# A change to a kernel

A Trainium2 kernel in Tile. Each change is traced through the code before it is run; then its result is given, and at the end why.

## The inputs

From the reference program:

~~~python
D_MODEL = 1024
BATCH = 1
SEQ = 512
DEPTH = 1
GRID_W = 64
CTX_LEN = 256
D_MIX = D_MODEL
HEAD_DIM = 64
D_NA = D_MIX // 2
D_RW = D_MIX - D_NA
H_NA = D_NA // HEAD_DIM
H_RW = D_RW // HEAD_DIM
NA_KH = 8
NA_KW = 16
NA_CB = 16
NA_CBW = 2 * NA_CB
RW_LORA_W = 64
RW_LORA_A = 64
RW_LORA_G = 128
N_DIR = 2
D_RW_IN = 3 * D_RW + N_DIR * (RW_LORA_W + RW_LORA_A) + RW_LORA_G
D_IN = 3 * D_NA + D_RW_IN
MOE_GROUPS = 4
MOE_PER_GROUP = 8
N_EXPERTS = MOE_GROUPS * MOE_PER_GROUP
MOE_TOPK = 2
D_EXPERT = 512
ROPE_THETA = 10000.0
NORM_EPS = 1e-6
RW_LN_EPS = 64e-5
NEG = -1e30
kernel_name = 'hymba_natten_rwkv7_hmoe_dit_block'
_drawn_inputs = setup_inputs
def setup_inputs(seed: int = 0) -> dict:
    key = jax.random.key(seed)
    ks = iter(jax.random.split(key, 40))
    f32 = jnp.float32
    nrm = lambda shape, s: jax.random.normal(next(ks), shape, f32) * s
    L, D = DEPTH, D_MODEL
    w0_base = jnp.tile(-6.0 + 5.0 * jnp.linspace(0.0, 1.0, HEAD_DIM, dtype=f32) ** 0.9, H_RW)
    return {
        'x': nrm((BATCH, SEQ, D), 1.0),
        'c': nrm((BATCH, D), 1.0),
        'ctx': nrm((BATCH, CTX_LEN, D), 1.0),
        'c_ctx': nrm((D,), 1.0),
        'w_mod': nrm((L, D, 6 * D), 0.5 * D ** -0.5),
        'b_mod': nrm((L, 6 * D), 0.02),
        'norm1_g': 1.0 + nrm((L, D), 0.02),
        'norm2_g': 1.0 + nrm((L, D), 0.02),
        'w_in': nrm((L, D, D_IN), D ** -0.5),
        'na_q_g': 1.0 + nrm((L, HEAD_DIM), 0.02),
        'na_k_g': 1.0 + nrm((L, HEAD_DIM), 0.02),
        'na_rpb': nrm((L, H_NA, 2 * NA_KH - 1, 2 * NA_KW - 1), 0.2),
        'rw_mu_prev': 0.5 * jax.random.uniform(next(ks), (L, D_RW_IN), f32),
        'rw_mu_next': 0.5 * jax.random.uniform(next(ks), (L, D_RW_IN), f32),
        'rw_w0': w0_base + nrm((L, N_DIR, D_RW), 0.1),
        'rw_w_up': nrm((L, N_DIR, RW_LORA_W, D_RW), 0.1),
        'rw_a0': nrm((L, N_DIR, D_RW), 0.1),
        'rw_a_up': nrm((L, N_DIR, RW_LORA_A, D_RW), RW_LORA_A ** -0.5),
        'rw_g_up': nrm((L, RW_LORA_G, D_RW), RW_LORA_G ** -0.5),
        'rw_k_k': 0.85 + nrm((L, D_RW), 0.02),
        'rw_k_a': 1.0 + nrm((L, D_RW), 0.02),
        'rw_r_k': nrm((L, H_RW, HEAD_DIM), 0.1),
        'rw_ln_g': 1.0 + nrm((L, D_RW), 0.02),
        'rw_ln_b': nrm((L, D_RW), 0.02),
        'w_out': nrm((L, D_MIX, D), D_MIX ** -0.5),
        'moe_wg': nrm((L, D, MOE_GROUPS), D ** -0.5),
        'moe_bg': nrm((L, MOE_GROUPS), 0.01),
        'moe_we': nrm((L, MOE_GROUPS, D, MOE_PER_GROUP), D ** -0.5),
        'moe_be': nrm((L, MOE_GROUPS, MOE_PER_GROUP), 0.01),
        'moe_w1': nrm((L, N_EXPERTS, D, D_EXPERT), D ** -0.5),
        'moe_w3': nrm((L, N_EXPERTS, D, D_EXPERT), D ** -0.5),
        'moe_w2': nrm((L, N_EXPERTS, D_EXPERT, D), D_EXPERT ** -0.5),
    }
def setup_inputs(seed=0):
    import zlib
    import numpy as np
    out = dict(_drawn_inputs(seed))
    spreads = {}
    factors = {'b_mod': 2.728,
     'norm1_g': 7.693,
     'norm2_g': 12.977,
     'na_q_g': 8.0,
     'na_k_g': 22.587,
     'na_rpb': 21.734,
     'rw_w_up': 4.942,
     'rw_a0': 8.0,
     'rw_k_k': 200.0,
     'rw_k_a': 200.0,
     'rw_ln_g': 200.0,
     'rw_ln_b': 200.0,
     'moe_bg': 33.839,
     'moe_be': 38.545}
    for name, (base, spread) in spreads.items():
        noise = np.random.default_rng([zlib.crc32(name.encode()), seed]).standard_normal(out[name].shape)
        drawn = base * np.exp(spread * noise) if base else spread * noise
        out[name] = __import__('jax').numpy.asarray(drawn.astype(out[name].dtype))
    for name, factor in factors.items():
        out[name] = (out[name] * factor).astype(out[name].dtype)
    return out
~~~

## The kernel

This version passes the check below. Parts that the changes do not touch are left out, as marked.

~~~python
import numpy as np
from contextlib import ExitStack
import concourse.bass as bass
import concourse.tile as tile
from concourse import mybir
from concourse._compat import with_exitstack
F32 = mybir.dt.float32
F32R = mybir.dt.float32r
I32 = mybir.dt.int32
BF16 = mybir.dt.bfloat16
AF = mybir.ActivationFunctionType
ALU = mybir.AluOpType
# ... lines 13 to 15 left out
D = 1024
KT = 8
SEQ = 512
CTX = 256
TOK = SEQ + CTX
NEG = -1e30
EPS = 1e-6
# ... lines 23 to 26 left out
def const_pack():
# ... lines 28 to 33 left out
    for k in range(2):
        rows = slice(64 * k, 64 * k + 64)
# ... lines 36 to 79 left out
RW_TILES = ['wd', 'ad'] + [f'{s}{p}' for p in range(4) for s in 'krv'] + ['gd']
RW_COLS = {'wd': 1536, 'ad': 1664, 'gd': 1792}
# ... lines 82 to 116 left out
    o['w_in'] = np.stack([w[:, a:a + 128].reshape(8, 128, 128).transpose(1, 0, 2) for a in cols])
    o['wup'] = np.concatenate([np.asarray(i['rw_w_up'][0]), np.asarray(i['rw_w0'][0])[:, None]], 1)
    o['aup'] = np.asarray(i['rw_a_up'][0]).reshape(128, 512)
    o['gup'] = np.asarray(i['rw_g_up'][0])
    o['lngb'] = np.stack([np.asarray(i['rw_ln_g'][0]), np.asarray(i['rw_ln_b'][0])])
    o['bias'] = bias_layout(np.asarray(i['na_rpb'][0]))
    o['w_out'] = np.asarray(i['w_out'][0])
    we = np.asarray(i['moe_we'][0]).transpose(1, 0, 2).reshape(1024, 32)
    o['wge'] = np.ascontiguousarray(np.concatenate([np.asarray(i['moe_wg'][0]), we], 1).reshape(8, 128, 36).transpose(1, 0, 2))
    o['bge'] = np.concatenate([np.asarray(i['moe_bg'][0]), np.asarray(i['moe_be'][0]).reshape(32)])[None]
    it = np.arange(224)
    o['ovf'] = np.ascontiguousarray(np.broadcast_to(np.stack([it % 32, it // 32 * 64 + 64], 1).astype(np.float32), (128, 224, 2)))
    o['ovi'] = (it % 32).astype(np.int32)[None]
    o['w1'] = np.asarray(i['moe_w1'][0])
    o['w3'] = np.asarray(i['moe_w3'][0])
    o['w2'] = np.asarray(i['moe_w2'][0])
    return {k: np.ascontiguousarray(v) for k, v in o.items()}
# ... lines 134 to 139 stand in the diff
RING = (5, 4)
class K:
    def __init__(s, ctx, tc, A, out, dbg=None):
        s.ctx, s.tc, s.nc, s.A, s.out = ctx, tc, tc.nc, A, out
        s.dbg = dbg or {}
        s.strict, s.filler, s.early = False, None, False
    def dump(s, name, ap):
        if name in s.dbg:
            s.nc.sync.dma_start(s.dbg[name], ap)
    def mm(s, out, l, r, start=True, stop=True):
        i = s.nc.tensor.matmul(out, l, r, start=start, stop=stop)
        return s.tc.keep_in_program_order(i) if s.strict else i
    def tr(s, out, x, ident=None):
        i = s.nc.tensor.transpose(out, x, s.ident if ident is None else ident)
        return s.tc.keep_in_program_order(i) if s.strict else i
    def fill(s, us):
        while us > 0 and s.filler is not None:
            c = next(s.filler, None)
# ... lines 158 to 161 left out
    def ps(s, shape=(128, 512), tag='g', name='pg'):
        pool, bufs = s.banks[tag]
        return pool.tile(list(shape), F32, name=name, tag=tag, bufs=bufs)
    def psum_pool(s, name, **tags):
        es = ExitStack()
        pool = es.enter_context(s.tc.tile_pool(name=name, bufs=1, space=PSUM, reuse_waits="tile"))
        for t, n in tags.items():
            s.banks[t] = (pool, n)
        return es
    def act(s, out, in_, f=AF.Copy, **k):
        return s.nc.scalar.activation(out, in_, f, **k)
    def rsqrt(s, y, v, t):
        ve = s.nc.vector
        ve.tensor_scalar(t.bitcast(I32), v.bitcast(I32), 1, None, op0=ALU.logical_shift_right)
        ve.tensor_scalar(y.bitcast(I32), t.bitcast(I32), -1.0, float(0x5f3759df), op0=ALU.mult, op1=ALU.add)
        for _ in range(3):
            ve.tensor_tensor(t, v, y, ALU.mult)
            ve.scalar_tensor_tensor(t, t, -0.5, y, op0=ALU.mult, op1=ALU.mult)
            ve.scalar_tensor_tensor(y, t, 1.5, y, op0=ALU.add, op1=ALU.mult)
# ... lines 181 to 184 left out
    def run(s):
        tc, nc, ctx = s.tc, s.nc, s.ctx
        L = s.L = ctx.enter_context(tc.tile_pool(name="keep", bufs=1, side="left"))
        s.dram = ctx.enter_context(tc.tile_pool(name="dram", bufs=1, space=DRAM))
        s.banks = {}
        ctx.enter_context(s.psum_pool("psi", ip=2, nt=1, rm=1))
# ... lines 191 to 194 left out
        s.ident = s.cst[:, C_ID:C_ID + 128]
        dt = s.dram.tile
        s.AR = dt([12, 128, 2, 4, 128], F32, name="ARd")
        s.BK = dt([12, 128, 2, 4, 128], F32, name="BKd")
        s.TT = dt([12, 128, 2, 4, 64], F32, name="TTd")
        s.VD = dt([768, 512], F32, name="VDd")
        s.NV = dt([768, 512], F32, name="NVd")
        s.QT = dt([4, 128, 512], F32, name="QTd")
        s.KTd = dt([4, 128, 768], F32, name="KTd")
        s.bonus = L.tile([128, 4, 8], F32, name="bonus")
        s.dec = L.tile([128, 192], F32, name="dec")
        s.gs = L.tile([128, 512], F32, name="gs")
        s.modv = L.tile([128, 16], F32, name="modv")
        s.gate = dt([2, 1024], F32, name="gated")
        s.small_params()
        A = ExitStack()
# ... lines 211 to 217 stand in the diff
        psa.close()
        s.psc = s.psum_pool("psc", ch=2, sp=2)
        s.mix = ExitStack()
        s.scan_and_attention(A)
        s.moe_phase(s.mix)
    def small_params(s):
        nc, L, prm = s.nc, s.L, s.prm
        s.mu0 = L.tile([128, 15], F32, name="mu0")
        nc.vector.tensor_tensor(s.mu0, prm[:, P_MU:P_MU + 15], prm[:, P_MU + 15:P_MU + 30], ALU.add)
        nc.vector.tensor_scalar(s.mu0, s.mu0, -1.0, 1.0, op0=ALU.mult, op1=ALU.add)
        s.qg = L.tile([128, 1], F32, name="qg")
        nc.vector.tensor_scalar(s.qg, prm[:, P_QG:P_QG + 1], 0.125, None, op0=ALU.mult)
        s.a0h = L.tile([128, 12], F32, name="a0h")
        nc.vector.tensor_scalar(s.a0h[:, 0:8], prm[:, P_A0:P_A0 + 8], 0.5, None, op0=ALU.mult)
        nc.vector.tensor_scalar(s.a0h[:, 8:12], prm[:, P_KA:P_KA + 4], 0.5, None, op0=ALU.mult)
        s.scc = L.tile([128, KT, 32], F32, name="scc")
        nc.vector.memset(s.scc, 0.0)
        t = L.tile([128, 16], F32, name="sct")
        cc = prm[:, P_CC:P_CC + 16]
        s.act(t, cc, AF.Tanh, scale=0.5)
        nc.vector.tensor_scalar(t, t, 0.5, 0.5, op0=ALU.mult, op1=ALU.add)
        nc.vector.tensor_tensor(s.scc[:, :, 0:2], t.rearrange("p (k m) -> p k m", m=2), cc.rearrange("p (k m) -> p k m", m=2), ALU.mult)
    def norm1(s):
        tc, nc = s.tc, s.nc
        with tc.tile_pool(name="p0", bufs=1, side="right", reuse_waits="tile") as P0:
            xs = []
            for i in range(6):
                xt = P0.tile([128, 1024], F32, name="xt", bufs=6)
# ... lines 246 to 277 stand in the diff
                mr = P0.tile([128, 512], F32, name="mr", bufs=2)
                s.act(mr, pm)
                pc = s.ps((128, 8), tag='nt', name="pc")
                for q in range(4):
                    s.mm(pc[:, 2 * q:2 * q + 2], mr[:, 128 * q:128 * q + 128], s.cst[:, C_SEL:C_SEL + 2])
                m = mc[:, j]
                for w in range(2):
                    b = P_BM + 8 * w + 2 * j
                    nc.vector.tensor_tensor(m[:, w], pc[:, 4 * w:4 * w + 4].rearrange("p (a b) -> p a b", b=2),
                                            s.prm[:, b:b + 2, None].to_broadcast([128, 2, 2]), ALU.add)
                nc.vector.scalar_tensor_tensor(m[:, 1], m[:, 1], 1.0, s.prm[:, P_N1 + 2 * j:P_N1 + 2 * j + 2, None].to_broadcast([128, 2, 2]),
                                               op0=ALU.add, op1=ALU.mult)
                for k in range(2):
                    kt = 2 * j + k
                    pl, pcx = s.ps(tag='pr', name="ptl"), s.ps((128, 256), tag='nt', name="ptc")
                    for i in range(6):
                        o = pl[:, i * 128:i * 128 + 128] if i < 4 else pcx[:, (i - 4) * 128:(i - 3) * 128]
                        s.tr(o, xs[i][:, kt * 128:kt * 128 + 128])
                    hs = P0.tile([128, TOK], F32, name="hs", bufs=2)
                    for z, (p, a, b) in enumerate(((pl, 0, 512), (pcx, 512, 768))):
                        sc, sh = m[:, 1, k, z:z + 1], m[:, 0, k, z:z + 1]
                        nc.vector.tensor_scalar(hs[:, a:b], p, sc, sh, op0=ALU.mult, op1=ALU.add)
                        s.act(s.hth[kt][:, a:b], p, AF.Identity, scale=sc, bias=sh)
                    nc.vector.tensor_tensor(s.htl[kt], hs, s.hth[kt].bitcast(F32), ALU.subtract)
# ... lines 302 to 304 left out
    def in_half(s, nm, b, tag, bufs):
        nc, PA = s.nc, s.PA
        w = PA.tile([128, 4, 128], F32, name="wraw", bufs=3)
        nc.sync.dma_start(w, s.A['w_in'][TILES.index(nm), :, 4 * b:4 * b + 4])
        wh = PA.tile([128, 4, 128], F32R, name=tag + "hi", bufs=bufs)
        wl = PA.tile([128, 4, 128], F32R, name=tag + "lo", bufs=bufs)
# ... lines 311 to 313 left out
    def in_load(s, nm, tag="w"):
        return [s.in_half(nm, b, "w", 4) for b in range(2)]
    def segs(s, nm):
        return [(0, 512)] + ([(512, 768)] if nm[0] in 'wakv' or nm[1] in 'kv' else [])
    def in_mm(s, nm, hs, tag='ip'):
        for a, b in s.segs(nm):
            pt = s.ps((128, b - a), tag=tag, name="ip")
            for kt in range(KT):
                wh, wl = hs[kt // 4]
                s.split_mm(pt, wh[:, kt % 4], wl[:, kt % 4], s.hth[kt][:, a:b], s.htl[kt][:, a:b], kt == 0, kt == KT - 1)
            yield pt, a, b
    def fill_tile(s, nm, tags, pts, swap=False):
# ... lines 326 to 329 left out
        pts += [(s.ps((128, b - a), tag=g, name="ip"), a, b) for g, (a, b) in zip(tags, segs)]
        for h in range(2):
            wh, wl = s.ahead.pop(0)
            for pt, a, b in (pts[::-1] if swap and h else pts):
                for k in range(4):
                    kt = 4 * h + k
                    s.split_mm(pt, wh[:, k], wl[:, k], s.hth[kt][:, a:b], s.htl[kt][:, a:b], kt == 0, kt == KT - 1)
                    if h == 0 or k < 3 or pt is not pts[0 if swap else -1][0]:
                        yield (b - a) * 3 / 2400
            if s.queue:
                s.ahead.append(s.in_half(*s.queue.pop(0), "f", 2))
# ... lines 341 to 348 left out
    def rwkv_prep(s):
        tc, nc, L, PA = s.tc, s.nc, s.L, s.PA
        with tc.tile_pool(name="pb", bufs=1, side="right", reuse_waits="tile") as PB:
            s.PB = PB
            wd = PB.tile([128, TOK], F32, name="ks", bufs=2)
            for x in s.first['wd']:
                s.shift('wd', wd, *x)
            s.th = []
            for d in range(2):
                t = PB.tile([65, TOK], F32, name=f"th{d}")
                nc.gpsimd.memset(t[64:65, :], 1.0)
                s.act(t[0:64, :], wd[64 * d:64 * d + 64, :], AF.Tanh)
                s.th.append(t)
            s.ad = PB.tile([128, TOK], F32, name="ad")
            for x in s.first['ad']:
                s.shift('ad', s.ad, *x)
            s.rope = PB.tile([128, 2, 512], F32, name="rope")
            nc.sync.dma_start(s.rope, s.A['rope'])
            s.ND = PB.tile([128, 32, 32], F32, name="ND")
            nc.gpsimd.memset(s.ND[:, 24:32, :], 0.0)
            s.ahead = None
            s.filler = s.prep_fill()
            NO = None
            for p in range(4):
                NO = s.rw_pair(p, NO)
            s.fill(SOLVE[0])
            s.solve_pe(3, NO)
            s.fill(1e9)
    def prep_fill(s):
        nc, PA = s.nc, s.PA
        pts = []
        yield from s.fill_tile('gd', ('rm',), pts)
        gd = PA.tile([128, TOK], F32, name="nr", bufs=2)[:, 0:512]
# ... lines 382 to 392 stand in the diff
        nc.vector.stream_shuffle(rot, t[:, 0:512], [(k + 16) % 32 for k in range(32)])
        nc.vector.tensor_tensor(rot, rot, s.rope[:, 1], ALU.mult)
        nc.gpsimd.tensor_tensor(t[:, 0:512], t[:, 0:512], s.rope[:, 0], ALU.mult)
        nc.vector.tensor_tensor(t[:, 0:512], t[:, 0:512], rot, ALU.add)
    def transposed(s, src, tags, name):
        p0, p1 = s.ps(tag=tags[0], name=name + "0"), s.ps((128, 256), tag=tags[-1], name=name + "1")
        for i in range(6):
            s.tr((p0[:, 128 * i:128 * i + 128] if i < 4 else p1[:, 128 * (i - 4):128 * (i - 3)]), src[:, 128 * i:128 * i + 128])
        return p0, p1
    def rw_pair(s, p, NO0):
        nc, PB, prm = s.nc, s.PB, s.prm
        P = s.tc.high_priority(FRONT) if p else ExitStack()
        with P:
            wk, wr = s.in_load(f'k{p}'), s.in_load(f'r{p}')
            k = PB.tile([128, TOK], F32, name="ks", bufs=2)
            for x in s.in_mm(f'k{p}', wk):
                s.shift(f'k{p}', k, *x)
# ... lines 410 to 412 left out
            s.act(sq, k, AF.Square, scale=kkc)
            wv = s.in_load(f'v{p}')
            r = PB.tile([128, 512], F32, name="rs", bufs=1)
# ... lines 416 to 418 left out
            pn = s.ps((128, 12), tag='pr', name="pnk")
# ... lines 420 to 423 left out
            s.rsqrt(sn[:, 0:12], sn[:, 12:24], sn[:, 24:36])
# ... lines 425 to 428 left out
            s.shift(f'v{p}', v, *next(g))
            p0, p1 = s.transposed(rex.rearrange("p a b -> p (a b)"), ('pr',), "pr")
# ... lines 431 to 433 left out
            s.shift(f'v{p}', v, *next(g))
# ... lines 435 to 455 left out
    def values(s, p, v):
        vt = s.PB.tile([128, 6, 128], F32, name="sq", bufs=2)
        p0, p1 = s.transposed(v, ('pr',), "pv")
# ... lines 459 to 461 left out
    def bonus_sums(s, p, r, k):
# ... lines 463 to 465 left out
        pb = s.ps((128, 8), tag='pr', name="pbo")
# ... lines 467 to 469 left out
    def rw_a(s, p, d, hf):
# ... lines 471 to 476 left out
        h = slice(64 * d, 64 * d + 64)
        pq = s.ps((128, 384), tag='pr', name="psg")
        for i in range(3):
            s.mm(pq[:, 128 * i:128 * i + 128], s.th[d][:, 384 * hf + 128 * i:384 * hf + 128 * i + 128], s.wup)
        sig = PB.tile([128, 3, 128], F32, name="sig", bufs=2)
        sf = sig.rearrange("p a b -> p (a b)")
        s.act(sf, pq, AF.Tanh, scale=0.5)
        nc.vector.tensor_scalar(sf, sf, 0.5, 0.5, op0=ALU.mult, op1=ALU.add)
        pa = s.ps((128, 384), tag='pr', name="paf")
        s.mm(pa, s.aup[h, :], s.ad[h, 384 * hf:384 * hf + 384])
        af = PB.tile([128, 384], F32, name="af", bufs=2)
        s.act(af, pa, AF.Tanh, scale=0.5, bias=s.a0h[:, 4 * d + p:4 * d + p + 1])
        return sig, af
    def rw_b(s, p, d, hf, sig, af, k, r, kk):
        nc, PB = s.nc, s.PB
        ein, eex = (slice(1, 65), slice(0, 64)) if d == 0 else (slice(0, 64), slice(1, 65))
        c3 = lambda t: t.rearrange("p (c t) -> p c t", t=64)
        f2 = lambda t: t.rearrange("p c a t -> p c (a t)")
        tk, c0 = slice(384 * hf, 384 * hf + 384), 6 * hf
        pe = s.ps((128, 390), tag='pr', name="pce")
# ... lines 497 to 502 left out
        q = 48 * d + 4 * c0 + p
        nc.gpsimd.tensor_copy(s.dec[:, q:q + 24].rearrange("p (c x) -> p c x", x=4)[:, :, 0], Ep[:, :, 64 if d == 0 else 0])
        AR = PB.tile([128, 6, 2, 64], F32, name="AR", bufs=2)
        BK = PB.tile([128, 6, 2, 64], F32, name="BK", bufs=3)
        b1 = PB.tile([128, 384], F32, name="b1", bufs=1)
        nc.vector.scalar_tensor_tensor(b1, af, 1.0, kk[:, tk], op0=ALU.add, op1=ALU.mult)
        nc.vector.tensor_scalar(af, af, -1.0, s.a0h[:, 8 + p:9 + p], op0=ALU.add, op1=ALU.mult)
        nc.vector.scalar_tensor_tensor(AR[:, :, 0, :], c3(kk[:, tk]), -1.0, Ep[:, :, eex], op0=ALU.mult, op1=ALU.mult)
        nc.vector.scalar_tensor_tensor(BK[:, :, 0, :], c3(b1), 0.5, Em[:, :, ein], op0=ALU.mult, op1=ALU.mult)
        nc.vector.scalar_tensor_tensor(af, af, 1.0, k[:, tk], op0=ALU.add, op1=ALU.mult)
        nc.gpsimd.tensor_tensor(BK[:, :, 1, :], c3(af), Em[:, :, ein], ALU.mult)
        nl = 6 if hf == 0 else 2
        nc.gpsimd.tensor_tensor(AR[:, 0:nl, 1, :], c3(r[:, 384 * hf:384 * hf + 64 * nl]), Ep[:, 0:nl, ein], ALU.mult)
        for a, b in s.runs(d, c0, c0 + 6):
            w = 128 if a < 8 else 64
            nc.sync.dma_start(s.at(s.AR, d, a, b)[:, :, d, p, 0:w].rearrange("c p f -> p c f"), f2(AR[:, a - c0:b - c0])[:, :, 0:w])
        for a, b in s.runs(d, c0, c0 + 6, d):
            nc.sync.dma_start(s.at(s.BK, d, a, b)[:, :, d, p].rearrange("c p f -> p c f"), f2(BK[:, a - c0:b - c0]))
        return AR, BK
# ... lines 522 to 528 stand in the diff
                rr, o = slice(64 * (q // 2), 64 * (q // 2) + 64), 32 * (q % 2)
                rhs = y[rr, c, 0, 32:64][:, None, :].to_broadcast([64, 2, 32]) if o else y[rr, c, 0, :]
                s.mm(pg[32 * q:32 * q + 32, 64 * c:64 * c + 64], x[rr, c, 0, o:o + 32], rhs)
        p3 = pg.rearrange("p (c t) -> p c t", t=64)
        u = slice(12 * d + c0, 12 * d + c0 + 6)
        nc.vector.tensor_tensor(s.ND[:, u, :], p3[:, :, 0:32], s.cst[:, None, C_G32:C_G32 + 32].to_broadcast([128, 6, 32]), ALU.mult)
        s.act(NO[:, u, :], p3[:, :, 32:64])
    def solve(s, p, NO):
        nc, PB = s.nc, s.PB
        M = PB.tile([128, 32, 32], F32, name="Mc")
        nc.vector.transpose(M, s.ND.rearrange("p u t -> p t u"))
        T = PB.tile([128, 32, 32], F32, name="Tc")
        s.act(T, M)
        nc.gpsimd.memset(T.rearrange("p a b -> p (a b)")[:, 0:1024:33], 1.0)
        for j in range(1, 31):
            n = 31 - j
            tmp = PB.tile([128, 256], F32, name="tmp", bufs=1)[:, :n * j].rearrange("p (a b) -> p a b", b=j)
# ... lines 546 to 552 left out
        TT = PB.tile([128, 24, 64], F32, name="TT")
        for q in range(4):
            rr, o = slice(32 * q, 32 * q + 32), 32 * (q % 2)
            for d in range(2):
                u = slice(12 * d, 12 * d + 12)
                src = (Tn if d else Ta)[rr, u]
                if q < 2:
                    s.act(TT[rr, u, o:o + 32], src)
                else:
                    nc.gpsimd.tensor_copy(TT[rr, u, o:o + 32], src)
                if q % 2 != d:
                    nc.gpsimd.memset(TT[rr, u, 32 - o:64 - o], 0.0)
        s.sol = Ta, Tn, TT
    def solve_pe(s, p, NO):
        nc, PB = s.nc, s.PB
        Ta, Tn, TT = s.sol
        P1 = PB.tile([128, 24, 32], F32, name="P1", tag="Tc")
# ... lines 570 to 583 stand in the diff
                    l, r = (Ta, P1) if d else (P1, Ta)
                    s.mm(pq2[ro[h], 32 * k:32 * k + 32], l[hi[h], u], r[hi[h], u])
            for h in range(2):
                s.act(TT[ro[h], 12 * d:12 * d + 12, (0 if d else 32):(32 if d else 64)],
                      pq2[ro[h], :].rearrange("p (u c) -> p u c", c=32))
            s.fill(SOLVE[1])
        for d in range(2):
            for a, b in s.runs(d, 0, 12, d):
                nc.sync.dma_start(s.at(s.TT, d, a, b)[:, :, d, p].rearrange("c p f -> p c f"), TT[:, 12 * d + a:12 * d + b])
    def runs(s, d, a, b, whole=False):
        return [(a, b)] if whole or not a < 8 < b else [(a, 8), (8, b)]
    def at(s, t, d, a, b):
        if d == 0:
            j = (a + 4) % 12
            return t[j:j + b - a]
        lo, hi = 12 - b, 12 - a
        return t[lo:hi][::-1]
    def na_prep(s, p):
        k, q, v = [f'n{x}{p}' for x in 'kqv']
        pk, pq, pv = [], [], []
        yield from s.fill_tile(k, ('rm', 'fq'), pk, True)
        kk = s.na_square('k', pk)
        yield 0.16
        yield from s.fill_tile(q, ('fq',), pq)
        qq = s.na_square('q', pq)
        yield 0.2
        s.na_sums('k', kk)
        yield 0.4
        n = 0
        for c in s.fill_tile(v, ('rm', 'fq'), pv):
            yield c
            n += 1
            if n == 5:
                yield s.na_norm('k', p, kk)
            if n == 8:
                s.na_sums('q', qq)
                yield 0.4
            if n == 13:
                yield s.na_norm('q', p, qq)
        vv = s.na_values(pv)
        yield 0.16
        yield s.na_store(p, vv)
    def na_square(s, g, pts):
        PA = s.PA
        gain = s.prm[:, P_KG:P_KG + 1] if g == 'k' else s.qg
        nr = PA.tile([128, TOK], F32, name="nr", bufs=2)
        sq = PA.tile([128, TOK], F32, name="nx", bufs=2)
        for pt, a, b in pts:
            s.act(nr[:, a:b], pt, AF.Copy, scale=gain)
            s.act(sq[:, a:b], pt, AF.Square)
        return nr, sq
    def na_sums(s, g, t):
        nc, PA = s.nc, s.PA
        n = TOK if g == 'k' else 512
        nb = n // 64
        nr, sq = t
# ... lines 640 to 642 left out
        st = PA.tile([128, 36], F32, name="nst", bufs=2)
        v = st[:, 12:12 + nb]
        nc.vector.tensor_scalar(v, pn[:, 0:nb], 1.0 / 64, EPS, op0=ALU.mult, op1=ALU.add)
        s.rsqrt(st[:, 0:nb], v, st[:, 24:24 + nb])
        s.act(sq[:, 0:n].rearrange("p (b f) -> p b f", f=64), st[:, 0:nb, None].to_broadcast([128, nb, 64]))
    def na_norm(s, g, p, t):
        nc = s.nc
        nr, rex = t
        if g == 'k':
            p0, p1 = s.transposed(rex, ('nt',), "pnt")
            nc.vector.tensor_tensor(nr[:, 0:512], nr[:, 0:512], p0, ALU.mult)
            nc.vector.tensor_tensor(nr[:, 512:768], nr[:, 512:768], p1, ALU.mult)
            nc.sync.dma_start(s.KTd[p], nr)
# ... lines 656 to 660 left out
        nc.vector.tensor_tensor(rex[:, 0:512].rearrange("f (b r c) -> f r b c", b=4, r=8), v(nr[:, 0:512]), v(p0), ALU.mult)
        nc.sync.dma_start(s.QT[p], rex[:, 0:512])
        return 0.43
    def na_values(s, pts):
        nr = s.PA.tile([128, TOK], F32, name="nr", bufs=2)
        for pt, a, b in pts:
            s.act(nr[:, a:b], pt)
        return nr
    def na_store(s, p, nr):
        nc, PA = s.nc, s.PA
        p0, p1 = s.transposed(nr, ('nt',), "pnv")
        vt = PA.tile([128, 6, 128], F32, name="nx", bufs=2)
        s.act(vt[:, 0:4].rearrange("p a b -> p (a b)"), p0)
        s.act(vt[:, 4:6].rearrange("p a b -> p (a b)"), p1)
        nc.sync.dma_start(s.NV[:, 128 * p:128 * p + 128].rearrange("(i t) f -> t i f", t=128), vt)
        return 0.65
    def rest_mods(s, q):
        nc, PA = s.nc, s.PA
        wsrc = s.A['w_mod'].rearrange("(k p) n -> p k n", p=128)
        def load(c0, k):
            w = PA.tile([128, 2, 512], F32, name="wm", bufs=2)
            nc.sync.dma_start(w, wsrc[:, k:k + 2, c0:c0 + 512])
# ... lines 683 to 689 stand in the diff
                for k in range(2):
                    kt = 2 * k2 + k
                    g = 32 * (kt % 4)
                    s.mm(pm[g:g + 32, :], s.scc[:, kt], ws[k2][:, k], kt < 4, kt >= 4)
                yield 0.43
            mr = PA.tile([128, 512], F32, name="nx", bufs=2)
            s.act(mr, pm)
            yield 0.0
            if q in (1, 2):
                pc = s.ps((128, 4), tag='nt', name="pc")
                for i in range(4):
                    s.mm(pc[:, i:i + 1], mr[:, 128 * i:128 * i + 128], s.cst[:, C_SEL:C_SEL + 1])
                b = P_BM + 16 + 8 * q + 4 * j
                o = 8 * (q - 1) + 4 * j
                nc.vector.tensor_tensor(s.modv[:, o:o + 4], pc, s.prm[:, b:b + 4], ALU.add)
            else:
                row = PA.tile([1, 512], F32, name="nr", bufs=2)
                nc.sync.dma_start(row, s.A['b_mod'][2 + q, 512 * j:512 * j + 512][None])
                pr = s.ps((1, 512), tag='nt', name="pgt")
                s.mm(pr, s.cst[:, C_SEL:C_SEL + 1], mr)
                nc.vector.tensor_tensor(row, row, pr, ALU.add)
                nc.sync.dma_start(s.gate[q // 3:q // 3 + 1, 512 * j:512 * j + 512], row)
            yield 0.4
    def scan_and_attention(s, A):
        tc, nc = s.tc, s.nc
        PCs, PNs, s.POs = ExitStack(), ExitStack(), ExitStack()
        PC = s.PC = PCs.enter_context(tc.tile_pool(name="pc", bufs=1, side="right", reuse_waits="tile"))
        s.BK2 = [PC.tile([128, 2, 4, 128], F32, name=f"BKj{b}") for b in range(2)]
        s.KB2 = [PC.tile([128, 2, 4, 128], F32, name=f"KBj{b}") for b in range(2)]
        s.ARz = [PC.tile([128, 2, 4, 2, 128], F32, name=f"ARz{b}") for b in range(2)]
        s.TTz = [PC.tile([128, 2, 4, 2, 64], F32, name=f"TTz{b}") for b in range(2)]
        for b in range(2):
            for t in (s.ARz[b], s.TTz[b]):
                f = t.rearrange("p d a h t -> p (d a) h t")
                nc.gpsimd.memset(f[0:64, :, 1], 0.0)
                nc.gpsimd.memset(f[64:128, :, 0], 0.0)
        s.gup = PC.tile([128, 512], F32, name="gup")
# ... lines 727 to 732 left out
        s.st = [s.scan_load(0), s.scan_load(1)]
# ... lines 734 to 759 left out
        s.ctx.enter_context(s.psum_pool("psg", g=4))
        s.out_end(acc)
    def other_work(s, A, PNs):
# ... lines 763 to 768 left out
        yield 10.0
        yield from s.attention()
# ... lines 771 to 773 left out
        yield from s.proj((1, 2), s.acc, range(4))
        while not s.early:
            yield 100.0
        yield from s.proj((1, 2), s.acc, range(4, 8))
# ... lines 778 to 782 left out
    def scan_load(s, j):
        nc, PC = s.nc, s.PC
        hs = [slice(64 * h, 64 * h + 64) for h in range(2)]
# ... lines 786 to 800 left out
    def couple(s, j, d):
        nc = s.nc
        AR, TT, UV, KB, G, BK = s.st[j]
        m = s.cst[:, C_GM + 128 * d:C_GM + 128 * d + 128]
        if j >= 4:
            for a in range(0, 4, 2):
                pg = s.ps(tag='sp', name="pgr")
                for p in range(a, a + 2):
                    s.mm(pg[:, 256 * (p - a):256 * (p - a) + 256], BK[:, d, p], AR[:, d, p])
                nc.vector.tensor_tensor(G[:, d, a:a + 2].rearrange("p a h t -> p (a h) t"), pg.rearrange("p (a b) -> p a b", b=128),
                                        m[:, None, :].to_broadcast([128, 4, 128]), ALU.mult)
        else:
            pg = s.ps(tag='sp', name="pgr")
            for p in range(4):
                s.mm(pg[64:128, 128 * p:128 * p + 128], BK[:, d, p, 64:128], AR[:, d, p, :, 0:64])
            nc.vector.tensor_tensor(G[64:128, d, :, :, 0:64].rearrange("p a h t -> p (a h) t"), pg[64:128].rearrange("p (a b) -> p a b", b=64),
                                    m[64:128, None, 0:64].to_broadcast([64, 8, 64]), ALU.mult)
    def turn(s, j, d):
        nc = s.nc
        AR, TT, UV, KB, G, BK = s.st[j]
# ... lines 821 to 825 left out
    def head(s, j):
        AR, TT, UV, KB, G, BK = s.st[j]
        s.pr = s.ps(tag='ch', name="pr")
        for d, p, h in s.UNITS:
            s.mm(s.pr[64 * h:64 * h + 64, 256 * d + 64 * p:256 * d + 64 * p + 64], G[64:128, d, p, h, 0:64], UV[64:128, d, 2 * p + h],
                 d == 0 and p == 0, j == 0 and d == 1 and p == 3)
    def scan_step(s, j):
        nc, PC = s.nc, s.PC
        AR, TT, UV, KB, G, BK = s.st[j]
# ... lines 835 to 837 left out
        hs = [slice(64 * h, 64 * h + 64) for h in range(2)]
        col = lambda d, p: slice(256 * d + 64 * p, 256 * d + 64 * p + 64)
        f4 = lambda t: t.rearrange("k (d p v) -> k d p v", d=2, v=64)
        pr = s.pr
        if j:
            for d, p, h in s.UNITS:
                s.mm(pr[hs[h], col(d, p)], AR[:, d, p, h, 0:64], S[:, d, p], False, d == 1 and p == 3)
        R = PC.tile([128, 512], F32, name="Rs", bufs=2)
        nc.vector.tensor_copy(R, pr)
# ... lines 847 to 876 left out
        if lat:
            po = s.ps(tag='sp', name="po")
            oh = [slice(64 * (c % 2), 64 * (c % 2) + 64) for c in cs]
# ... lines 880 to 896 left out
        s.st.append(s.scan_load(j + 2) if j < 10 else None)
# ... lines 898 to 900 left out
    def finish_a(s, i):
# ... lines 902 to 906 left out
        st = PC.tile([128, 24], F32, name="fst", bufs=2)
        bc = lambda t: t[:, :, None].to_broadcast([128, 8, 64])
        nc.vector.tensor_reduce(st[:, 0:8], h8(o), AX.X, ALU.add)
        nc.vector.tensor_scalar(st[:, 0:8], st[:, 0:8], 1.0 / 64, None, op0=ALU.mult)
        nc.vector.tensor_tensor(h8(o), h8(o), bc(st[:, 0:8]), ALU.subtract)
        sq = PC.tile([128, 512], F32, name="fsq", bufs=1)
        s.act(sq, o, AF.Square)
        nc.vector.tensor_reduce(st[:, 8:16], h8(sq), AX.X, ALU.add)
        nc.vector.tensor_scalar(st[:, 8:16], st[:, 8:16], 1.0 / 64, LN_EPS, op0=ALU.mult, op1=ALU.add)
        s.rsqrt(st[:, 0:8], st[:, 8:16], st[:, 16:24])
        nc.vector.tensor_tensor(h8(o), h8(o), bc(st[:, 0:8]), ALU.mult)
# ... lines 918 to 921 left out
    def finish_b(s, i):
        nc = s.nc
        o = s.oacc[:, i]
        pg = s.ps(tag='sp', name="pgg")
        s.mm(pg, s.gs[:, 128 * i:128 * i + 128], s.gup)
        nc.vector.tensor_tensor(o, o, pg, ALU.mult)
# ... lines 928 to 930 left out
        tk = slice(128 * i, 128 * i + 128)
# ... lines 932 to 953 left out
    def att_load(s, p):
# ... lines 955 to 957 left out
        for h in range(2):
            rr = slice(64 * h, 64 * h + 64)
# ... lines 960 to 963 left out
    def attention(s):
        S, PT, po = {}, {}, {}
        for u in range(-1, 17):
            p, cb = divmod(u, 4)
            if 0 < u < 17:
                s.att_out(u - 1, PT, po)
                yield 0.95
            for h in range(2):
                if 0 <= u < 16:
                    s.att_turn(u, h, S, PT)
                    yield 0.45
                if u < 15:
                    if h == 0 and u % 4 == 3 and u > 0 or u == -1 and h == 0:
                        if (u + 1) // 4 < 3:
                            s.kp.append(s.att_load((u + 1) // 4 + 1))
                    s.att_score(u + 1, h, S)
                    yield 0.9
    def att_score(s, u, h, S):
# ... lines 982 to 986 left out
        sc = s.ps(tag='ip', name="psc")
        qq = s.qz[p % 2][:, h, 128 * cb:128 * cb + 128]
        s.mm(sc[:, 0:256], qq, kw)
        s.mm(sc[:, 256:512], qq, k[:, 512:768])
# ... lines 991 to 995 left out
        nc.vector.tensor_tensor_reduce(out=v(t), in0=v(sc), in1=bias, scale=1.0, scalar=-3e38,
                                       op0=ALU.add, op1=ALU.max, accum_out=m[:, 0:1])
        nc.vector.tensor_scalar(m[:, 1:2], m[:, 0:1], -1.0, None, op0=ALU.mult)
        s.act(t, t, AF.Exp, bias=m[:, 1:2], accum_out=m[:, 2:3])
# ... lines 1000 to 1007 left out
    def att_out(s, u, PT, po):
# ... lines 1009 to 1011 left out
        if cb == 0:
            po[p] = s.ps(tag='rm', name="pon")
# ... lines 1014 to 1024 left out
    COLS = [slice(512 * hd, 512 * hd + 512) for hd in range(2)]
    def accs(s):
        return [[s.ps(tag=t, name="acc") for t in tt] for tt in (('ip', 'ip'), ('nt', 'rm'))]
    def out_setup(s):
        nc = s.nc
        PO = s.PO = s.POs.enter_context(s.tc.tile_pool(name="po", bufs=1, side="left", reuse_waits="tile"))
        s.g1 = PO.tile([128, 1024], F32, name="g1")
        nc.sync.dma_start(s.g1, s.gate[0:1].to_broadcast([128, 1024]))
        wge = PO.tile([128, KT, 36], F32, name="wge")
# ... lines 1034 to 1038 left out
        s.wgs = PO.tile([128, KT, 36], F32, name="wgs")
        nc.vector.tensor_tensor(s.wgs, wge, s.sc2[:, :, None].to_broadcast([128, KT, 36]), ALU.mult)
# ... lines 1041 to 1043 left out
    def router_bias(s):
        pr = s.ps((1, 36), name="pbr")
        for kt in range(KT):
            s.mm(pr, s.modv[:, kt:kt + 1], s.wge[:, kt], kt == 0, kt == KT - 1)
        s.nc.vector.tensor_tensor(s.brow, s.brow, pr, ALU.add)
# ... lines 1049 to 1051 left out
    def wout(s, kt, hd):
        nc, PO = s.nc, s.PO
        w = PO.tile([128, 512], F32, name="wo", bufs=4)
        nc.sync.dma_start(w, s.A['w_out'][128 * kt:128 * kt + 128, s.COLS[hd]])
# ... lines 1056 to 1060 left out
    def proj(s, two, acc, kts):
        todo = [(kt, hd) for kt in kts for hd in range(2)]
        ws = [s.wout(*x) for x in todo[:2]]
        for n, (kt, hd) in enumerate(todo):
            if n + 2 < len(todo):
                ws.append(s.wout(*todo[n + 2]))
            wh, wl = ws[n]
            for z, i in enumerate(two):
                t = slice(128 * i, 128 * i + 128)
                s.split_mm(acc[z][hd], s.mixh[:, kt, t], s.mixl[:, kt, t], wh, wl, kt == 0, kt == KT - 1)
                yield 0.65
# ... lines 1072 to 1102 left out
    def norm2(s, i):
        nc, PO = s.nc, s.PO
        st = PO.tile([128, 4], F32, name="st2", bufs=2)
        jk = PO.tile([128, 512], BF16, name="jk2", bufs=2)
        xt = PO.tile([128, 8, 128], F32, name="xnt", bufs=2)
        x = s.x1[:, i]
        for b in range(2):
            c = s.COLS[b]
            (nc.vector if b else nc.gpsimd).tensor_tensor(x[:, c], x[:, c], s.ot[i, b], ALU.add)
            s.act(jk, x[:, c], AF.Square, accum_out=st[:, b:b + 1])
# ... lines 1113 to 1120 left out
        nc.vector.tensor_tensor(st[:, 1:2], st[:, 0:1], st[:, 1:2], ALU.add)
        nc.vector.tensor_scalar(st[:, 1:2], st[:, 1:2], 1.0 / D, EPS, op0=ALU.mult, op1=ALU.add)
        r = s.rs2[:, i:i + 1]
        s.rsqrt(r, st[:, 1:2], st[:, 3:4])
        pl = s.ps((128, 36), name="plg")
        for kt in range(KT):
            s.mm(pl, xt[:, kt], s.wgs[:, kt], kt == 0, kt == KT - 1)
# ... lines 1128 to 1132 left out
    def moe_phase(s, mix):
        tc, nc = s.tc, s.nc
        with ExitStack() as es:
            s.rings = [es.enter_context(tc.tile_pool(name="wt0", bufs=1, side="right", reuse_waits="tile"))]
# ... lines 1137 to 1140 left out
            s.rings.append(es.enter_context(tc.tile_pool(name="wt1", bufs=1, side="left", reuse_waits="tile")))
            with tc.tile_pool(name="pm", bufs=1, side="left", reuse_waits="tile") as PM:
# ... lines 1143 to 1158 left out
    def route(s, PO, lg):
        nc = s.nc
        T = lambda n, *sh: PO.tile([128, *sh], F32, name=n)
# ... lines 1162 to 1168 left out
        pg = T("pg", 4)
        nc.vector.reciprocal(pg, z)
        pr = T("pr", 4, 4, 8)
        for i in range(4):
            nc.vector.tensor_tensor(pr[:, i], e[:, i], ohg[:, i, :, None].to_broadcast([128, 4, 8]), ALU.mult)
        es = T("es", 4, 8)
        nc.vector.tensor_reduce(es, pr.rearrange("p i g e -> p i e g"), AX.X, ALU.add)
# ... lines 1176 to 1184 left out
        nc.vector.tensor_tensor(w1, w1, pg, ALU.mult)
# ... lines 1186 to 1229 left out
    def moe_batch(s, PM, b):
# ... lines 1231 to 1237 left out
        for kt in range(KT):
            if kt % 2 == 0:
                pg = s.ps(name="pga")
            o = pg[:, 256 * (kt % 2):256 * (kt % 2) + 256]
            c = slice(128 * kt, 128 * kt + 128)
# ... lines 1243 to 1246 left out
            s.act(HS[:, kt], o, AF.Identity, scale=s.sc2[:, kt:kt + 1], bias=s.modv[:, kt:kt + 1])
        ys, ohts = [], []
        for q in range(2):
            y, oht = s.moe_pair(PM, e0 + 2 * q, OH[:, :, 2 * q:2 * q + 2], HS[:, :, 128 * q:128 * q + 128])
            ys.append(y)
            ohts.append(oht)
        for hd in range(2):
            c = slice(512 * hd, 512 * hd + 512)
# ... lines 1255 to 1264 left out
    def moe_pair(s, PM, e, OH, HS):
        nc = s.nc
        hs = [slice(64 * h, 64 * h + 64) for h in range(2)]
# ... lines 1268 to 1280 left out
        for m in ('w1', 'w3'):
            ph = s.ps(tag='ip', name="ph")
            for b in range(2):
                ws = [s.wload(e + h, m, b) for h in range(2)]
                for k in range(4):
                    kt = 4 * b + k
                    for h in range(2):
                        s.mm(ph[hs[h], :], HS[:, kt, hs[h]], ws[h][:, k], kt == 0, kt == KT - 1)
            hh.append(ph)
# ... lines 1290 to 1299 left out
        for hd in range(2):
            py = s.ps(tag=('rm' if hd else 'nt'), name="py")
            c = slice(512 * hd, 512 * hd + 512)
            ws = [s.wload(e + h, 'w2', hd) for h in range(2)]
            for f in range(4):
                for h in range(2):
                    s.mm(py[hs[h], :], hT[:, f, hs[h]], ws[h][:, f], f == 0, f == 3)
# ... lines 1307 to 1311 left out
    def overflow(s):
# ... lines 1313 to 1315 left out
        with tc.If(mx > 64):
            with tc.tile_pool(name="pv", bufs=1, side="right") as PV:
# ... lines 1318 to 1332 left out
    def overflow_body(s, PV, it, e, tab):
# ... lines 1334 to 1354 left out
        pg = s.ps(name="pvg")
        for kt in range(KT):
            o = pg[:, 64 * kt:64 * kt + 64]
            c = slice(128 * kt, 128 * kt + 128)
# ... lines 1359 to 1361 left out
            s.act(HS[:, kt], o, AF.Identity, scale=s.sc2[:, kt:kt + 1], bias=s.modv[:, kt:kt + 1])
# ... lines 1363 to 1368 left out
        for m in ('w1', 'w3'):
# ... lines 1370 to 1372 left out
            for kt in range(KT):
                s.mm(ph, HS[:, kt], w[:, kt], kt == 0, kt == KT - 1)
            hh.append(ph)
# ... lines 1376 to 1385 left out
        for hd in range(2):
            c = slice(512 * hd, 512 * hd + 512)
# ... lines 1388 to 1405 left out
def kernel(**inputs):
    import concourse.bacc as bacc
    from concourse.bass_utils import run_bass_kernel_spmd
# ... lines 1409 to 1411 left out
    out = nc.dram_tensor("out_0_dram", (SEQ, D), F32, kind="ExternalOutput").ap()
# ... lines 1413 to 1415 left out
    return r.results[0]["out_0_dram"].reshape(1, SEQ, D)
~~~

## The check

Each version is built for the chip and then run in the instruction-level simulator with its race detector on. The run must end, and the outputs must be finite and agree with the reference within bounds. A version can fail by a data race, a semaphore race, a deadlock, NaN or inf, wrong values, a read of memory that it has not written, or a refusal by the build. The simulator fills memory that was never written with NaN and refuses most reads of bytes that still belong to an earlier tile. Tile gives a tile its slot at its first write; tiles of one tag take their slots in the order in which the code first writes them, while other ready work may be reordered; a deadlock over slots is found when the kernel is built.

## Change 1, to the kernel above

~~~diff
--- before.py
+++ after.py
@@ -134,6 +134,7 @@
 ORDER = (1, 2, 0, 3)
 FILL = (2.2, 2.2, 2.6)
 FRONT = 400
+MODS = 3
 DIRS = (1.0, 1.0, 1.0)
 SOLVE = (20.0, 0.8)
 FILLERS = ['gd'] + [f'n{s}{p}' for p in range(4) for s in 'kqv']
@@ -211,7 +212,7 @@
         s.PA = A.enter_context(tc.tile_pool(name="pa", bufs=1, side="left", reuse_waits="tile"))
         s.hth = [s.PA.tile([128, TOK], F32R, name=f"hth{k}") for k in range(KT)]
         s.htl = [s.PA.tile([128, TOK], F32R, name=f"htl{k}") for k in range(KT)]
-        psa = s.psum_pool("psa", pr=2, sv=1, fq=1)
+        psa = s.psum_pool("psa", pr=2, mo=1, fq=1)
         s.strict = True
         s.norm1()
         s.rwkv_prep()
@@ -246,32 +247,35 @@
                 nc.sync.dma_start(xt, s.A['x'][i * 128:i * 128 + 128] if i < 4 else s.A['ctx'][(i - 4) * 128:(i - 3) * 128])
                 xs.append(xt)
             wsrc = s.A['w_mod'].rearrange("(k p) n -> p k n", p=128)
+            names, tags = ('wd', 'ad'), (('ip', 'ip'), ('rm', 'fq'))
             blocks = []
             for j in range(4):
-                wm = P0.tile([128, KT, 2, 256], F32, name="wm", bufs=2)
+                wm = P0.tile([128, KT, 2, 256], F32, name="wm", bufs=3)
                 for w in range(2):
                     nc.sync.dma_start(wm[:, :, w], wsrc[:, :, 1024 * w + 256 * j:1024 * w + 256 * j + 256])
                 blocks.append(wm)
-            rs = P0.tile([128, 6], F32, name="rs")
-            for i in range(6):
-                jk = P0.tile([128, 1024], BF16, name="jk", bufs=2)
-                st = P0.tile([128, 2], F32, name="st", bufs=6)
-                s.act(jk, xs[i], AF.Square, accum_out=st[:, 0:1])
-                nc.vector.tensor_scalar(st[:, 0:1], st[:, 0:1], 1.0 / D, EPS, op0=ALU.mult, op1=ALU.add)
-                s.rsqrt(rs[:, i:i + 1], st[:, 0:1], st[:, 1:2])
-                nc.vector.tensor_scalar(xs[i], xs[i], rs[:, i:i + 1], None, op0=ALU.mult)
-            names, tags = ('wd', 'ad'), (('ip', 'ip'), ('rm', 'fq'))
+                if j == 0:
+                    ws = {n: s.in_load(n) for n in names}
             s.first = {n: [(s.ps((128, b - a), tag=g, name="ip"), a, b) for g, (a, b) in zip(tg, ((0, 512), (512, 768)))] for n, tg in zip(names, tags)}
-            ws = {n: s.in_load(n, f"e{n}") for n in names}
             def early(j):
                 for n in names:
                     for kt in (2 * j, 2 * j + 1):
                         for pt, a, b in s.first[n]:
                             wh, wl = ws[n][kt // 4]
                             s.split_mm(pt, wh[:, kt % 4], wl[:, kt % 4], s.hth[kt][:, a:b], s.htl[kt][:, a:b], kt == 0, kt == KT - 1)
+            rs, ss, sc = [P0.tile([128, 6], F32, name=n) for n in ("rs", "ss", "sc")]
+            for i in range(6):
+                jk = P0.tile([128, 1024], BF16, name="jk", bufs=2)
+                s.act(jk, xs[i], AF.Square, accum_out=ss[:, i:i + 1])
+                if i % 3 == 2:
+                    c = slice(i - 2, i + 1)
+                    nc.vector.tensor_scalar(ss[:, c], ss[:, c], 1.0 / D, EPS, op0=ALU.mult, op1=ALU.add)
+                    s.rsqrt(rs[:, c], ss[:, c], sc[:, c])
+                    for k in range(i - 2, i + 1):
+                        nc.vector.tensor_scalar(xs[k], xs[k], rs[:, k:k + 1], None, op0=ALU.mult)
             mc = P0.tile([128, 4, 2, 2, 2], F32, name="mc")
             for j in range(4):
-                pm = s.ps(tag='sv', name="pm")
+                pm = s.ps(tag='mo', name="pm")
                 for kt in range(KT):
                     g = 32 * (kt % 4)
                     s.mm(pm[g:g + 32, :], s.scc[:, kt], blocks[j][:, kt].rearrange("p a b -> p (a b)"), kt < 4, kt >= 4)
@@ -382,11 +386,17 @@
         s.shift('gd', gd, *pts[0])
         s.act(s.gs, gd, AF.Tanh, scale=0.5)
         nc.vector.tensor_scalar(s.gs, s.gs, 0.5, 0.5, op0=ALU.mult, op1=ALU.add)
+        def mods():
+            for q in range(4):
+                yield from s.rest_mods(q)
+        m, n = mods(), 0
         for p in range(4):
-            yield from s.na_prep(p)
-            if p < 2:
-                yield from s.rest_mods(2 * p)
-                yield from s.rest_mods(2 * p + 1)
+            for c in s.na_prep(p):
+                yield c
+                n += 1
+                if n % MODS == 0:
+                    yield next(m, 0.0)
+        yield from m
     def do_rope(s, t):
         nc, PB = s.nc, s.PB
         rot = PB.tile([128, 512], F32, name="rot", bufs=2)
@@ -522,7 +532,7 @@
     def rw_c(s, p, d, hf, AR, BK, NO):
         nc = s.nc
         c0 = 6 * hf
-        pg = s.ps((128, 384), tag='sv', name="pmg")
+        pg = s.ps((128, 384), tag='pr', name="pmg")
         x, y = (BK, AR) if d == 0 else (AR, BK)
         for c in range(6):
             for q in range(4):
@@ -570,14 +580,14 @@
         lo, hi = [slice(64 * h, 64 * h + 32) for h in range(2)], [slice(64 * h + 32, 64 * h + 64) for h in range(2)]
         for d in range(2):
             us = range(12 * d, 12 * d + 12)
-            pq = s.ps((128, 384), tag='sv', name="pp1")
+            pq = s.ps((128, 384), tag='pr', name="pp1")
             for k, u in enumerate(us):
                 for h in range(2):
                     s.mm(pq[hi[h], 32 * k:32 * k + 32], NO[lo[h], u], Tn[lo[h], u])
             for h in range(2):
                 s.act(P1[hi[h], 12 * d:12 * d + 12].rearrange("p u c -> p (u c)"), pq[hi[h], :])
             s.fill(SOLVE[1])
-            pq2 = s.ps((128, 384), tag='sv', name="pp2")
+            pq2 = s.ps((128, 384), tag='pr', name="pp2")
             ro = hi if d else lo
             for k, u in enumerate(us):
                 for h in range(2):
@@ -683,7 +693,7 @@
             return w
         for j in range(2):
             c0 = 2048 + 1024 * q + 512 * j
-            pm = s.ps(tag='rm', name="pm")
+            pm = s.ps(tag='mo', name="pm")
             ws = [load(c0, 0)]
             for k2 in range(4):
                 ws.append(load(c0, 2 * k2 + 2)) if k2 < 3 else None
~~~

### Trace

1. Hunks in order.
 - Constants: adds `MODS = 3`.
 - `psa` pool: tag `sv` becomes `mo`, one bank as before.
 - `norm1` loads: `wm` goes from 2 to 3 slots, and `in_load` for `wd` and `ad` moves after block 0.
 - `norm1` statistics: tiles `rs`, `ss`, `sc` of [128, 6], reciprocal roots in groups of three.
 - `norm1` product: `pm` uses `mo`.
 - `prep_fill`: `rest_mods(0..3)` is now stepped once after every third yield of `na_prep`.
 - `rw_c` and `solve_pe`: `pmg`, `pp1`, `pp2` use `pr`.
 - `rest_mods`: `pm` moves from `rm` to `mo`.

2. PSUM total. `psi` holds ip 2 + nt 1 + rm 1 = 4 banks, and `psa` holds pr 2 + mo 1 + fq 1 = 4. That makes 8, the number the Trainium skill's PSUM page gives. No printed line still asks for `sv`.

3. SBUF growth. One `wm` is 8·2·256·4 = 16384 bytes per partition, so the pool grows by 16 KiB. Printed P0 tiles: xt 24 + wm 48 + jk 4 + mr 4 + hs 6 = 86 KiB plus small ones. PA: hth/htl 48, wraw 6, whi/wlo 16, filler halves 8, nr/nx 12, wm 8, about 98 KiB. The total with `keep` cannot be formed exactly because `cst` and others are left out; the printed parts make 184 KiB against about 208.

4. Do the moved loads stall? `in_load` ignores its tag argument and always asks for `"w", 4`. Two names by two halves fill four `whi` and four `wlo` slots, as before. The fourth `wraw` needs one of three earlier ones split, which depends on loads already issued. Block 3 of `wm` waits for the `pm` matmuls of j=0, which need only block 0 and `scc`. Nothing there points backwards.

5. Are the statistics read before they are written? At i=2, `ss[:, 0:3]` has columns 0, 1 and 2 from the three `accum_out` writes; at i=5, columns 3 to 5 likewise. `rsqrt` writes `sc` before reading it, and writes `rs` before `xs[k]` is scaled. The later rebinding of Python name `sc` comes after all uses of the tile. Distinct names give distinct tags, as with `hth{k}`. This closes.

6. `pr` banks: `pmg` is read by the `ND` product and the `NO` activation, both after its matmuls, then freed. `pp1` is read into P1 before `pp2`'s matmuls need it. Two slots suffice for these uses.

7. Interleaving: how many yields has `na_prep`? For k, `segs` gives two parts, so `fill_tile` makes 2·2·4 − 1 = 15 yields; `yield 0.16` is number 16. For q, one part gives 7 yields, 17 to 23; `na_square('q')` runs, and `yield 0.2` is 24. `na_sums('k')` then yields 25. v gives 15 yields plus three inserted: v's fifth is 30, `na_norm('k')` is 31, v's sixth is 32, `na_sums('q')` is 35, `na_norm('q')` is 41, v ends at 43. Values yields 44 and store 45. Lines 326 to 329 of `fill_tile` are left out; the printed yield condition leaves the last step to the caller, consistent with these counts.

8. `rest_mods` makes six yields per j: four matmul groups, then `mr` written, then `pc` or `row`. `m` steps t = 5, 11, 17, 23, 29, ... write `mr = PA.tile(..., name="nx", bufs=2)`; the following step reads it on TensorE. Each p supplies 45/3 = 15 steps.

9. p=0, tag `nx` with two slots. t=5 is at yield 15: `mr` takes a slot before `na_square('k')` takes the other. t=6 at yield 18 reads and frees it. `na_square('q')` then takes the free slot. t=11 at yield 33 comes after `na_norm('k')` has read the k tile, so a slot comes free; t=12 at yield 36 reads `mr`. For `nr`, `row` at yield 18 follows `gd` and k's tile and reuses `gd`'s slot; q's tile can use `row`'s slot from the free pool after its store. `row` at 36 follows k's norm and store. The first trip closes.

10. p=1 starts at t=16. t=17 is at local yield 6, where earlier `nx` tiles have no later readers. t=23 is the eighth step, at local yield 24. By then `na_square('k')` (before 16) and `na_square('q')` (before 24) have both written their `sq`, both tag `nx`. Does either die early? k's `sq` is read by `na_sums('k')`, rewritten with the broadcast root, and transposed in `na_norm('k')` through `s.transposed(rex, ('nt',), "pnt")`, before yield 31. q's lives until `na_norm('q')`, before yield 41. The `mr` of t=23 is a third tile in two slots, both still needed.

11. Can the needed release run first? Step t=24 is at local yield 27 and belongs to q=1, j=1, so it issues `s.mm(pc[:, i:i + 1], mr[...], ...)`. `s.strict = True` was set before `norm1`, so every `mm` and `tr` passes through `keep_in_program_order`. The `pc` matmuls precede the k transposes at 31. Hence `pc` matmul waits for `s.act(mr, pm)`, that waits for an `nx` slot, the slot waits for `na_norm`'s transpose of `rex`, and the transpose is ordered behind the `pc` matmul. This is a cycle.

12. Could the other slot open it? q's `sq` is transposed still later, also on TensorE behind `pc`. Could the pacing of `fill` alter it? `fill` only draws items from the generator, so the order inside `prep_fill` is fixed by yield counts. Before the change, `rest_mods` ran only after `na_prep` had finished, when no k or q tile was awaiting its norm.

13. `mo` in `rest_mods`: `pm` is held across `na_prep` steps, but no other filler work uses that bank. The `wm` tag in PA is used by modulation loads only. Neither adds a fault.

14. Weighing: statistics, banks and early loads close. The `nx` cycle in pair 1 follows from the printed yields and strict TensorE order on every schedule, and slot cycles are found at build. The forecast is a deadlock over the two `nx` slots; the residual doubt is in left-out yields.

Verdict before the run: it deadlocks (chance of passing: 5 in 100).

### Result

The version deadlocked.

~~~text
DeadlockException: Deadlock detected!
Tile nx_2829 (needed by I-2830, InstActivation from kernel.py::173) is waiting for a slot of tag 'nx' (without tag= or offset=, a tile's tag is its name) of pool 'pa' (bufs=2); all of that tag's slots are held by nx_2661, nx_2826.
Tile whi_3228 (needed by I-3230, InstActivation from kernel.py::173) is waiting for a slot of tag 'whi' (without tag= or offset=, a tile's tag is its name) of pool 'pa' (bufs=4); all of that tag's slots are held by whi_3140, whi_3146, whi_3152, whi_3158.
Tile wm_3022 (needed by I-3023, InstDMACopy from kernel.py::692) is waiting for a slot of tag 'wm' (without tag= or offset=, a tile's tag is its name) of pool 'pa' (bufs=2); all of that tag's slots are held by wm_2964, wm_2966.
Tile wraw_3515 (needed by I-3516, InstDMACopy from kernel.py::312) is waiting for a slot of tag 'wraw' (without tag= or offset=, a tile's tag is its name) of pool 'pa' (bufs=3); all of that tag's slots are held by wraw_3226, wraw_3232, wraw_3400.
Tile fhi_3402 (needed by I-3404, InstActivation from kernel.py::173) is waiting for a slot of tag 'fhi' (without tag= or offset=, a tile's tag is its name) of pool 'pa' (bufs=2); all of that tag's slots are held by fhi_2766, fhi_2821.
If the tiles on a line above must be live at the same time, raise bufs= for their tag or give some of them another tag.
  line 1423, in kernel: with tile.TileContext(nc) as tc:
~~~

## Trying a fix

Steps 10 and 11 found it: nx_2829 is likely `mr`, and nx_2661 and nx_2826 are likely the k and q `sq`. `mr` needs a slot outside `nx`. Tag `wm` fits without more SBUF: its earlier tiles have only earlier matmuls as readers.

~~~diff
--- before.py
+++ after.py
@@ -703,5 +703,5 @@
                     s.mm(pm[g:g + 32, :], s.scc[:, kt], ws[k2][:, k], kt < 4, kt >= 4)
                 yield 0.43
-            mr = PA.tile([128, 512], F32, name="nx", bufs=2)
+            mr = PA.tile([128, 512], F32, name="mr", tag="wm", bufs=2)
             s.act(mr, pm)
             yield 0.0
~~~

All `wm` matmuls of a j precede `mr`, and the reader of `mr` precedes the next j's loads, so both slots release forwards. The 2 KiB tile fits the 4 KiB slot. `row` in `nr` finds a slot whose readers are earlier. The remaining risks are a fault hidden behind pair 1, such as `pr` across left-out lines, and the uncounted SBUF total after the larger `wm` in `norm1`. Chance of passing: 84 in 100.

The patched version passed the check.

The pass confirms that moving `mr` out of `nx` breaks the cycle, and that the SBUF total, which step 3 could not form, fits. It does not show which pair blocked, and the patched version was not run on a chip. The patch cures the fault. It gives up some prefetch: one of the two first loads of the next j waits until the readers of `mr` are done. A third `nx` slot would also break this cycle, for 3 KiB more per partition; it was not run, and the printed lines do not show that SBUF has room for it.

## Why change 1 failed

The deciding rules are that a tag's tiles share its `bufs` slots and that `keep_in_program_order` fixes the order on TensorE. The first is in the code and the message, the second in the code. The slots of a tag must not all wait for instructions that are ordered behind a reader of the waiting tile. Before the change, `rest_mods` ran only after `na_prep` had ended, when no k or q square awaited its norm.

On a chip. The build stops while the instructions are being ordered, so no program exists and nothing reaches a chip.

The trace in hindsight. Steps 10 and 11 decided it, and their counts hold: 15 + 1 + 7 + 1 = 24 yields up to that point, 45 yields per pair, and 15 steps of `mods()` in each of pairs 0 to 2. Pair 0 closes as step 9 says. The result bears out the order that step 7 had to assume for the left-out lines of `fill_tile`: between the ids of nx_2826 and nx_2829 there is room for exactly two instructions, which fits the two activations of `na_square('q')` with `mr` directly after them, as the count predicts. That this is pair 1 remains likely, not shown. The trace named no second fault, and the patched version showed none.

To carry over. When two streams of work in one strictly ordered generator are interleaved, count for each shared tag the tiles alive at every switch point, over every trip, and check whether the instruction that frees a slot is ordered behind a reader of the tile that waits for it.
